# A change to a kernel

A Trainium2 kernel in raw Bass. Each change is traced through the code before it is run; then its result is given, and at the end why.

## The inputs

From the reference program:

~~~python
D_MODEL = 2048
BATCH = 1
SEQ = 256
DEPTH = 1
DEC_BATCH = 8
DEC_SEQ = 8
PAST_LEN = 1024
PAGE_SIZE = 128
HEAD_DIM = 64
RW_WIDTH = D_MODEL // 2
RW_HEADS = RW_WIDTH // HEAD_DIM
AT_WIDTH = D_MODEL - RW_WIDTH
AT_HEADS = AT_WIDTH // HEAD_DIM
MIX_WIDTH = RW_WIDTH + AT_WIDTH
DECAY_LORA = 64
ICLR_LORA = 64
GATE_LORA = 128
GN_EPS = 64e-5
IDX_HEADS = 16
IDX_DIM = 64
TOPK_MAX = 256
Q_BLOCK = 128
N_BUCKETS = 32
MAX_DISTANCE = 128
MEM_TOKENS = 256
X_HEADS = 4
X_HEAD_DIM = 128
X_WIDTH = X_HEADS * X_HEAD_DIM
N_GROUPS = 4
EXPERTS_PER_GROUP = 8
N_EXPERTS = N_GROUPS * EXPERTS_PER_GROUP
TOP_K_EXPERT = 2
D_EXPERT = 512
MOE_BLOCK = 64
NORM_EPS = 1e-6
RW_SPLITS = [RW_WIDTH, 2 * RW_WIDTH, 3 * RW_WIDTH, 3 * RW_WIDTH + DECAY_LORA, 3 * RW_WIDTH + DECAY_LORA + ICLR_LORA]
RW_PROJ = 3 * RW_WIDTH + DECAY_LORA + ICLR_LORA + GATE_LORA
AT_PROJ = 3 * AT_WIDTH + IDX_HEADS * IDX_DIM + IDX_DIM + IDX_HEADS
PROJ_WIDTH = RW_PROJ + AT_PROJ
~~~

The reference program's inputs, by name, type and shape:

~~~text
x_prompt: float32 [1, 256, 2048]
x_sample: float32 [8, 8, 2048]
mem_prompt: float32 [1, 256, 2048]
cache_k: float32 [1, 80, 128, 16, 64]
cache_v: float32 [1, 80, 128, 16, 64]
cache_idx_k: float32 [1, 80, 128, 64]
page_table: int32 [8, 8]
state_wkv: float32 [1, 8, 16, 64, 64]
state_shift: float32 [1, 8, 3328]
cache_mem_k: float32 [1, 8, 256, 4, 128]
cache_mem_v: float32 [1, 8, 256, 4, 128]
g_mix: float32 [1, 2048]
w_in: float32 [1, 2048, 7504]
mu_shift: float32 [1, 3328]
rw_w0: float32 [1, 1024]
rw_w2: float32 [1, 64, 1024]
rw_a0: float32 [1, 1024]
rw_a2: float32 [1, 64, 1024]
rw_g2: float32 [1, 128, 1024]
rw_kk: float32 [1, 1024]
rw_ka: float32 [1, 1024]
rw_rk: float32 [1, 16, 64]
rw_ln_g: float32 [1, 1024]
rw_ln_b: float32 [1, 1024]
w_out: float32 [1, 2048, 2048]
g_cross: float32 [1, 2048]
g_mem: float32 [1, 2048]
w_cq: float32 [1, 2048, 512]
w_ck: float32 [1, 2048, 512]
w_cv: float32 [1, 2048, 512]
w_co: float32 [1, 512, 2048]
g_ffn: float32 [1, 2048]
w_rg: float32 [1, 2048, 4]
b_rg: float32 [1, 4]
w_re: float32 [1, 2048, 32]
b_re: float32 [1, 32]
w_e1: float32 [1, 32, 2048, 512]
w_e3: float32 [1, 32, 2048, 512]
w_e2: float32 [1, 32, 512, 2048]
rel_bias: float32 [32, 16]
g_final: float32 [2048]
~~~

## The kernel

This version passes the check below. Parts that the changes do not touch are left out, as marked.

~~~python
from contextlib import ExitStack
import numpy as np
import concourse.bass as bass
from concourse import mybir
F32 = mybir.dt.float32
I32 = mybir.dt.int32
ALU = mybir.AluOpType
ACT = mybir.ActivationFunctionType
AXX = mybir.AxisListType.X
P = 128
D = 2048
KT = D // P
SP_, SS = 256, 64
TOK = SP_ + SS
DB, T = 8, 8
# ... lines 16 to 22 left out
ATT = 33
# ... lines 24 to 27 left out
PAST, PAGE, NPG = 1024, 128, 8
KEYS = PAST + SS
# ... lines 30 to 107 left out
def build(nc, I, O, C):
    st = ExitStack()
    with st:
        def keep(name, shape, dt=F32):
            return st.enter_context(nc.sbuf_tensor(name, shape, dt))
        sems = Semaphores(nc, st)
        sem, pool_dma_sem = sems.new, sems.of_pool_dma
        bank = [st.enter_context(nc.psum_tensor(f"bank{i}", [P, 512], F32)) for i in range(8)]
        cm = keep("cm", [P, CONSTS["c_main"].shape[1]])
        cw = lambda n: cm[:, CW[n][0]:CW[n][0] + CW[n][1]]
        prm = keep("prm", [P, 2, P])
        pcol = lambda n: prm[:, PRM[n][0] // P, PRM[n][0] % P:PRM[n][0] % P + PRM[n][1]]
        fr = keep("fr", [P, RWT, TOK])
        ph = (nc, pool_dma_sem, sem, bank, cm, cw, pcol, prm, fr)
        rev_d = nc.dram_tensor("rev_d", (NH, REV), F32, kind="Internal").ap()
        tp_d = nc.dram_tensor("tp_d", (NH, P, 3 * P), F32, kind="Internal").ap()
        bs_d = nc.dram_tensor("bs_d", (NH, T, KEYS), F32, kind="Internal").ap()
        ao_d = nc.dram_tensor("ao_d", (P, HP, TOK), F32, kind="Internal").ap()
        with ExitStack() as tmp:
            al = lambda n, s, d=F32: tmp.enter_context(nc.sbuf_tensor(n, s, d))
            S = {"vts": al("vts", [SS, AT]), "cd": al("cd", [P, CONSTS["c_dsa"].shape[1]]), "qn": al("qn", [P, HP, SS]), "kn": al("kn", [P, HP, SS]),
                 "pti": al("pti", [1, DB * NPG], I32), "nms": al("nms", [SS, KEYS]), "aos": al("aos", [P, HP, SS]), "ss": al("ss", [P, DB, RWT])}
            S["ht"] = al("ht", [P, KT, TOK])
            wproj = al("w", [P, 2, KT, PCH])
            with ExitStack() as tmp1:
# ... lines 133 to 138 stand in the diff
                sems.clear()
                dsa_select(ph, I, O, pj, S)
                sems.clear()
                dsa_prompt(ph, I, O, pj, tp_d, ao_d, S)
                sems.clear()
            sample_attention(ph, I, O, pj, bs_d, ao_d, S)
            sems.clear()
        with ExitStack() as tmp:
            al = lambda n, s, d=F32: tmp.enter_context(nc.sbuf_tensor(n, s, d))
            R = {"t": [al(f"t{i}", [P, HP, TOK])[:, :, :] for i in range(1, 7)] + [al("ar", [P, 2, HP, TOK])]}
            R["al"] = al
            rwkv_prepare(ph, I, O, C, R)
            sems.clear()
            rwkv_core(ph, I, O, R)
            sems.clear()
            rwkv_finish(ph, I, O, C, ao_d, R)
            sems.clear()
        x1 = keep("x1", [P, 3, D])
        with ExitStack() as tmp:
            al = lambda n, s, d=F32: tmp.enter_context(nc.sbuf_tensor(n, s, d))
            S = {"x1": x1, "mk": al("mk", [P, 2, XW]), "mv": al("mv", [P, 2, XW]), "mkt": al("mkt", [P, XH, MEM]), "qt": al("qt", [P, XH, TOK])}
            mix_out(ph, I, O, S)
            sems.clear()
            cross(ph, I, O, S)
            sems.clear()
        with ExitStack() as tmp:
            al = lambda n, s, d=F32: tmp.enter_context(nc.sbuf_tensor(n, s, d))
            S = {"x1": x1, "hn": al("hn", [P, 3, D]), "cmo": al("cmo", [P, CONSTS["c_moe"].shape[1]]), "c_moe": C["c_moe"],
                 "gates": al("gates", [P, 3, NE]), "slot": al("slot", [P, 3, NE]), "rounds": al("rounds", [P, 1], I32),
                 "w": al("wexp", [P, RING, 2, 4 * DE]), "s_w": [sems.lasting(f"wexp_in{i}") for i in range(RING)]}
            route(ph, I, S)
            sems.clear()
            experts(ph, I, S)
            sems.clear()
            finish(ph, I, O, S)
class Semaphores:
# ... lines 175 to 180 left out
    def lasting(self, name):
        return self.kept.enter_context(self.nc.semaphore(name))
# ... lines 183 to 200 left out
    nc, pool_dma_sem, sem, bank, cm, cw, pcol, prm, fr = ph
# ... lines 202 to 235 left out
                g = 4 * t + q
                if g >= 2:
                    e.wait_ge(tpr, g - 1)
                for a in range(4):
                    k = 4 * q + a
                    ins = e.transpose(bank[tb[q % 2]][:, a * m:(a + 1) * m], out[:m, t, k * P:(k + 1) * P],
                                      cw("ident")[:m, :m])
                ins.then_inc(tpm, 1)
    return act, dve, pe, (tpr, 4 * n)
PCH = 256
IQ0, K0, V0, Q0 = 1, 9, 17, 25
FILL_SELECT, FILL_PROMPT = KT * (ATT - K0), 96
class Projection:
    def __init__(self, sems, bank, w, ht, fa, fr, win):
        self.bank, self.w, self.ht, self.win = bank, w, ht, win
        self.s_w = [sems.lasting("win0_in"), sems.lasting("win1_in")]
        self.made, self.taken = sems.lasting("f_made"), sems.lasting("f_taken")
        self.pe_at, self.act_at, self.sp_at = 0, 0, 0
        at_tiles = [32] + list(range(24, 32)) + list(range(8, 24)) + list(range(8))
        self.n = ATT + RWT
        self.dst = [fa[:80, 32, :]] + [fa[:, i, :] for i in at_tiles[1:]] + [fr[:, i, :] for i in range(RWT)]
# ... lines 257 to 263 stand in the diff
            c = self.sp_at
            if c >= 2:
                sp.wait_ge(self.made, max(n for n in range(self.n) if self.chunk[n] == c - 2) + 1)
            col, width = self.cols[c]
            sp.dma_start(self.w[:, c % 2, :, 0:width], self.win[:, :, col:col + width]).then_inc(self.s_w[c % 2], 16)
            self.sp_at += 1
    def multiply(self, e, count):
        for _ in range(count):
            n, k = divmod(self.pe_at, KT)
            c, width = self.chunk[n], self.width[n]
            j = P * (n - self.chunk.index(c))
            if k == 0:
                e.wait_ge(self.s_w[c % 2], 16 * (c // 2 + 1))
                same = [m for m in range(n) if self.bank_no[m] == self.bank_no[n]]
                if same:
                    e.wait_ge(self.taken, same[-1] + 1)
            ins = e.matmul(self.bank[self.bank_no[n]][:width, 0:TOK], self.w[:, c % 2, k, j:j + width], self.ht[:, k, :],
                           start=(k == 0), stop=(k == KT - 1))
            if k == KT - 1:
                ins.then_inc(self.made, 1)
            self.pe_at += 1
    def take(self, a, upto):
        while self.act_at < min(upto, self.n):
            n = self.act_at
            a.wait_ge(self.made, n + 1)
            a.activation(self.dst[n], self.bank[self.bank_no[n]][:self.width[n], 0:TOK], ACT.Copy).then_inc(self.taken, 1)
            self.act_at += 1
def project(ph, I, C, pj, rev_d, tp_d, bs_d, S):
    nc, pool_dma_sem, sem, bank, cm, cw, pcol, prm, fr = ph
    ht, ss, cd, pti, ki, ci = S["ht"], S["ss"], S["cd"], S["pti"], S["ki"], I["cache_idx_k"][0]
    frf = fr[:, :, :].rearrange("p n c -> p (n c)")
    junk, bk, rv = frf[:, 0:D], frf[0:32, D:D + REV], frf[0:NH, 0:REV]
    with ExitStack() as tmp:
        al = lambda n, s, d=F32: tmp.enter_context(nc.sbuf_tensor(n, s, d))
        x = al("x", [P, 3, D])
        stats = al("stats", [P, 4, 3])
        prin = al("prin", [P, 2, P])
        ssin = al("ssin", [104, 2, P])
        rb = al("rb", [32, NH])
    s_ss, ss_turned, ss_done = sem("state_shift_in"), sem("ss_turned"), sem("ss_copied")
# ... lines 304 to 310 stand in the diff
    def load_params(eng, names, s_):
        for name in names:
            r0, k = PRM[name]
            src = (I[name][0] if name != "rw_rk" else I[name][0].rearrange("h d -> (h d)")).rearrange("(r p) -> r p", p=P)
            eng.dma_start(prin[r0 % P:r0 % P + k, r0 // P, :], src).then_inc(s_, 16)
    names = list(PRM)
    by_pool, by_act = names[0::2], names[1::2]
    def params_in(eng):
        eng.wait_ge(s_prin[0], 16 * len(by_pool))
        eng.wait_ge(s_prin[1], 16 * len(by_act))
    with nc.Block() as block:
        @block.sync
        def _(sp):
            for t, (t0, m) in enumerate(TILES):
                src = I["x_prompt"][0] if t < 2 else I["x_sample"].rearrange("b t d -> (b t) d")
                sp.dma_start(x[:m, t, :], src[t0 % SP_:t0 % SP_ + m, :]).then_inc(s_x[t], 16)
                if t == 0:
                    sp.dma_start(cm[:, :], C["c_main"]).then_inc(s_c, 16)
            src = I["state_shift"][0].rearrange("b (c p) -> (b c) p", p=P)
            for g in range(2):
                sp.dma_start(ssin[:, g, :], src[104 * g:104 * g + 104, :]).then_inc(s_ss, 16)
            params_in(sp)
            pj.load(sp, 2)
            sp.dma_start(bk, C["c_bkt"]).then_inc(s_bk, 16)
# ... lines 335 to 345 stand in the diff
            sp.dma_start(tp_d, bass.AP(rev_d.tensor, PAST + T - 1 - P, [[REV, NH], [-1, P], [1, 3 * P]])).then_inc(s_rv, 16)
            L = PAST + T - 1
            sp.dma_start(bs_d[:, :, 0:PAST], bass.AP(rev_d.tensor, T - 1, [[REV, NH], [-1, T], [1, PAST]])).then_inc(s_rv, 16)
# ... lines 349 to 355 stand in the diff
        def _(g):
            load_params(g, by_pool, s_prin[0])
            g.wait_ge(s_prin[0], 16 * len(by_pool))
        @block.scalar
        def _(a):
            load_params(a, by_act, s_prin[1])
            act_n(a)
            for i in range(3):
                pj.take(a, i + 1)
                a.wait_ge(rv_made, i + 1)
                a.activation(rv[:, 512 * i:512 * i + 512], bank[5][:NH, :], ACT.Copy).then_inc(rv_read, 1)
            pj.take(a, K0)
        @block.vector
        def _(v):
            for g, r in enumerate(PRM_GROUPS):
                v.wait_ge(s_prt, 2)
                v.tensor_copy(prm[:, g, 0:r], bank[5][:, g * P:g * P + r]).then_inc(s_prm, 1)
            v.wait_ge(s_prm, 2)
            dve_n(v)
            v.wait_ge(ss_turned, 2)
            v.tensor_copy(ss[:, :, :], bank[4][:, 0:208].rearrange("p (b c) -> p b c", b=DB)).then_inc(ss_done, 1)
        @block.tensor
        def _(e):
# ... lines 379 to 388 left out
            for i in range(3):
                pj.multiply(e, KT)
                if i == 0:
                    e.wait_ge(s_bk, 32)
                else:
                    e.wait_ge(rv_read, i)
                e.matmul(bank[5][:NH, :], rb[:, :], bk[:, 512 * i:512 * i + 512], start=True, stop=True).then_inc(rv_made, 1)
            pj.multiply(e, KT * (K0 - 3))
# ... lines 397 to 400 left out
def rwkv_prepare(ph, I, O, C, R):
    nc, pool_dma_sem, sem, bank, cm, cw, pcol, prm, fr = ph
# ... lines 403 to 419 left out
    with nc.Block() as block:
# ... lines 421 to 465 left out
        def _(a):
            a.activation(fr[0:64, 24, :], fr[0:64, 24, :], ACT.Tanh).then_inc(squashed, 1)
            a.activation(fr[:, 25, :], fr[:, 25, :], ACT.Sigmoid).then_inc(squashed, 1)
            def take(n, dst, func, bias=0.0):
                a.wait_ge(z_made, n + 1)
                a.activation(dst, bank[n % 4][:, 0:TOK], func, **({} if func == ACT.Copy else {"bias": bias})).then_inc(z_read, 1)
            for j in range(8):
                take(j, t1[:, j, :], ACT.Sigmoid, pcol("rw_w0")[:, j:j + 1])
            for j in range(8):
                take(8 + j, t2[:, j, :], ACT.Sigmoid, pcol("rw_a0")[:, j:j + 1])
            a.wait_ge(ns_made, 1)
            a.activation(nr[:, :], bank[4][0:NH, 0:TOK], ACT.Sqrt).then_inc(nr_root, 1)
            for j in range(8):
                take(16 + j, t6[:, j, :], ACT.Copy)
# ... lines 480 to 485 left out
            for j in range(8):
                take(24 + j, fr[:, j, :], ACT.Copy)
# ... lines 488 to 517 left out
def rwkv_core(ph, I, O, R):
    nc, pool_dma_sem, sem, bank, cm, cw, pcol, prm, fr = ph
# ... lines 520 to 568 left out
    def parts(gi, place):
# ... lines 570 to 573 left out
        if ti == 2:
            if odd:
                yield "step", gi - 1, c
            else:
                if c:
                    yield "export", gi - 1, c - 1
                yield "load", gi - 1, c
# ... lines 581 to 584 left out
    with nc.Block() as block:
# ... lines 586 to 662 left out
        def _(v):
            d = chain_of(v, cch)
            n = {"step": 0, "ready": 0, "load": 0, "export": 0}
# ... lines 666 to 668 left out
            def chain(gi, place):
                for part, cg, c in parts(gi, place):
# ... lines 671 to 677 left out
                    if part == "load" or (ti == 0 and c == 0):
                        if n["export"]:
                            v.wait_ge(so_turned, n["export"])
                        if part == "load":
                            n["load"] += 1
                            v.wait_ge(si_turned, n["load"])
# ... lines 684 to 688 left out
                    if part == "load":
# ... lines 690 to 743 left out
        def _(e):
            n = {"step": 0, "ready": 0, "load": 0, "export": 0}
            half = lambda z, h: z[HD * (h % 2):HD * (h % 2) + HD]
            def chain(gi, place):
                for part, cg, c in parts(gi, place):
# ... lines 749 to 762 left out
                    if part == "load":
                        nb = n["load"]
# ... lines 765 to 769 left out
                        n["load"] += 1
# ... lines 771 to 864 left out
    nc, pool_dma_sem, sem, bank, cm, cw, pcol, prm, fr = ph
# ... lines 866 to 920 left out
def dsa_select(ph, I, O, pj, S):
    nc, pool_dma_sem, sem, bank, cm, cw, pcol, prm, fr = ph
    fa, ik2, vtp, vts, ikw, nm, cd, iqs, wts, ki, nms = [S[n] for n in ("fa", "ik2", "vtp", "vts", "ikw", "nm", "cd", "iqs", "wts", "ki", "nms")]
    frf = fr[:, 0:13, :].rearrange("p n c -> p (n c)")
    kd = frf[:, 0:2048].rearrange("p (i n a d) -> p i n a d", i=2, n=NPG, a=2)
# ... lines 926 to 928 left out
    with ExitStack() as tmp:
        al = lambda n, s, d=F32: tmp.enter_context(nc.sbuf_tensor(n, s, d))
        rl = al("rl", [P, 2, SP_])
        acc = al("acc", [P, 2, SP_])
        m8 = al("m8", [P, 8])
        need = al("need", [P, 1])
        wsc = al("wsc", [P, 2, NH])
        rln = al("srln", [P, DB, SS])
        sc = al("ssc", [SS, KEYS])
        turns = al("turns", [P, 2, KEYS])
        cum = al("cum", [P, KEYS])
        one = al("one", [P, 1])
    s_ik = sem("ik_doubled")
    ikw_made, ikw_read, kt_made, kt_read, s_kv = sem("ikw_turned"), sem("ikw_read"), sem("kv_turned"), sem("kv_read"), [sem(f"kv_out{t}") for t in range(3)]
    dot_made, relu_done, acc_done, dch, wt_made = sem("dots_made"), sem("relu_done"), sem("acc_done"), sem("sel_chain"), sem("wt_made")
    iqs_ready, wts_ready = sem("iqs_ready"), sem("wts_ready")
    kd_done, kit_made, kit_read, sdot_made, srelu_done, sc_made, sc_read = [sem("s_" + n) for n in (
        "dup", "ki_turned", "ki_taken", "dots", "relu", "scores", "scores_read")]
    new_dots, new_relu, new_made = sem("s_new_dots"), sem("s_new_relu"), sem("s_new_scores")
    groups = []
    for t, (t0, m) in enumerate(TILES):
        groups += [(t, t0, m, 8 + 4 * i, "k", 4 * i) for i in range(2)] + [(t, t0, m, 16 + 4 * i, "v", 4 * i) for i in range(2)]
# ... lines 951 to 957 stand in the diff
            for i in range(2):
                sp.dma_start(ik2[64 * i:64 * i + 64, :], fa[0:64, 32, :]).then_inc(s_ik, 16)
            sp.wait_ge(ikw_read, 3)
            for t, (t0, m) in enumerate(TILES):
                o_ = O["ik_p"][0, 0] if t < 2 else O["ik_s"][0].rearrange("b s d -> (b s) d")
                sp.dma_start(o_[t0 % SP_:t0 % SP_ + m, :], ikw[:m, t, 0:HD]).then_inc(s_kv[t], 16)
            pj.load(sp, 17)
            for t, (t0, m) in enumerate(TILES):
                for i, n in enumerate("kv"):
                    sp.wait_ge(kt_read, 4 * t + 2 * i + 2)
                    o_ = (O[n + "_p"][0, 0].rearrange("s h d -> s (h d)") if t < 2 else O[n + "_s"][0].rearrange("b s h d -> (b s) (h d)"))
                    src = ktok[:m, t % 2, :] if n == "k" else vtp[:, t, :] if t < 2 else vts[:, :]
                    sp.dma_start(o_[t0 % SP_:t0 % SP_ + m, :], src).then_inc(s_kv[t], 16)
            pj.load(sp, 19)
            for t in range(3):
                sp.wait_ge(s_kv[t], 48)
        @block.gpsimd
        def _(g):
            for b in range(DB):
                if b >= 2:
                    g.wait_ge(kit_made, 2 * (b - 1))
                g.tensor_copy(kd[:, b % 2, :, :, :], ki[:, b, :, :].unsqueeze(2).to_broadcast([P, NPG, 2, HD])).then_inc(kd_done, 1)
        @block.tensor
        def _(e):
# ... lines 982 to 987 stand in the diff
                nk = P * (qt + 1)
                r = slice(HD * (h % 2), HD * (h % 2) + HD)
                if n >= 4:
                    e.wait_ge(relu_done, n - 3)
                e.matmul(bank[n % 4][:, 0:nk], fa[r, 24 + h // 2, P * qt:P * qt + P], ik2[r, 0:nk], start=True, stop=True).then_inc(dot_made, 1)
                pj.multiply(e, 1)
            e.wait_ge(relu_done, len(units))
            e.wait_ge(iqs_ready, 1)
            for b in range(DB):
                ins = e.matmul(bank[4][:, SS * b:SS * b + SS], spread_q(b), ik2[:, SP_:], start=True, stop=True)
            ins.then_inc(new_dots, 1)
            def turn(b):
                e.wait_ge(kd_done, b + 1)
                for i in range(2):
                    if b:
                        e.wait_ge(kit_read, 2 * (b - 1) + i + 1)
                    for n in range(4):
                        ins = e.transpose(bank[i][:, n * P:(n + 1) * P], kd[:, b % 2, 4 * i + n, :, :].rearrange("p a d -> p (a d)"), cw("ident"))
                    ins.then_inc(kit_made, 1)
            def weigh(b):
                for i in range(2):
# ... lines 1009 to 1013 left out
            for b in range(DB):
# ... lines 1015 to 1021 left out
                pj.multiply(e, 4)
# ... lines 1023 to 1025 left out
                        e.wait_ge(srelu_done, 2 * (b - 1) + i + 1)
                    e.matmul(bank[2 + i][:, :], spread_q(b), kit[:, i, :], start=True, stop=True).then_inc(sdot_made, 1)
                pj.multiply(e, 4)
                weigh(b)
            pj.multiply(e, KT * (Q0 - tail))
            e.wait_ge(pj.taken, Q0)
            for g, (t, t0, m, c, kind, o) in enumerate(groups):
                if g >= 2:
                    e.wait_ge(kt_read, g - 1)
                for i in range(4):
                    ins = e.transpose(bank[g % 2][:m, i * P:(i + 1) * P], fa[:, c + i, t0:t0 + m], cw("ident"))
                ins.then_inc(kt_made, 1)
                pj.multiply(e, 10)
            pj.multiply(e, KT * ATT - pj.pe_at)
        @block.scalar
        def _(a):
            for t, (t0, m) in enumerate(TILES):
                a.wait_ge(ikw_made, t + 1)
                a.activation(ikw[:m, t, :], bank[t][:m, 0:80], ACT.Copy).then_inc(ikw_read, 1)
            for n, (qt, h) in enumerate(units):
                nk = P * (qt + 1)
                a.wait_ge(dot_made, n + 1)
# ... lines 1048 to 1057 stand in the diff
                    if b:
                        a.wait_ge(sdot_made, 2 * (b - 1) + i + 1)
                    a.activation(kit[:, i, :], bank[i][:, :], ACT.Copy).then_inc(kit_read, 1)
            take(0)
            for b in range(DB):
                for i, (c0, c1) in enumerate(cols):
                    a.wait_ge(sdot_made, 2 * b + i + 1)
                    if b:
                        a.wait_ge(sc_made, b)
# ... lines 1067 to 1073 stand in the diff
                if kind == "k":
                    if t == 2 and o == 0:
                        a.wait_ge(s_kv[0], 48)
                    dst = ktok[:m, t % 2, o * P:o * P + 512]
                else:
                    dst = vtp[:, t, o * P:o * P + 512] if t < 2 else vts[:, o * P:o * P + 512]
                a.activation(dst, bank[g % 2][:m, :], ACT.Copy).then_inc(kt_read, 1)
                pj.take(a, Q0 + 10 * g // KT)
            pj.take(a, ATT)
        @block.vector
        def _(v):
            d = chain_of(v, dch)
            d(v.memset(one[:, :], 1.0))
            d(v.memset(wts[:, :], 0.0))
            d(v.memset(acc[:, :, :], 0.0))
            v.wait_ge(ikw_read, 3)
            d(v.tensor_scalar(wsc[:, :, :], ikw[:, 0:2, HD:HD + NH], IDXW, None, ALU.mult))
            def accumulate(n):
                qt, h = units[n]
                nk = P * (qt + 1)
                v.wait_ge(relu_done, n + 1)
                v.scalar_tensor_tensor(acc[:, qt, 0:nk], rl[:, n % 2, 0:nk], wsc[:, qt, h:h + 1], acc[:, qt, 0:nk], ALU.mult, ALU.add).then_inc(acc_done, 1)
# ... lines 1096 to 1110 left out
            for qt in range(2):
# ... lines 1112 to 1115 left out
                for r in range(top_turns(TOPK_P)):
                    top_turn(v, d, r, scp, turns, m8, TOPK_P, nk, P)
                top_mask(v, d, scp, m8, turns[:, 0, 0:nk], turns[:, 1, 0:nk], cum[:, 0:nk], one[:, 0:1].to_broadcast([P, nk]), need, TOPK_P, nm[:, qt, 0:nk], P)
# ... lines 1119 to 1125 left out
            for r in range(top_turns(TOPK_S)):
                top_turn(v, d, r, sc[:, :], turns, m8, TOPK_S, KEYS, SS)
            top_mask(v, d, sc[:, :], m8, turns[0:SS, 0, :], turns[0:SS, 1, :], cum[0:SS, :], one[0:SS, 0:1].to_broadcast([SS, KEYS]), need, TOPK_S, nms[:, :], SS)
# ... lines 1129 to 1148 left out
def dsa_prompt(ph, I, O, pj, tp_d, ao_d, S):
    nc, pool_dma_sem, sem, bank, cm, cw, pcol, prm, fr = ph
    fa, vt, nm, ao = S["fa"], S["vtp"], S["nm"], S["aop"]
    with ExitStack() as tmp:
        al = lambda n, s, d=F32: tmp.enter_context(nc.sbuf_tensor(n, s, d))
        bp = al("bp", [P, 2, 2, SP_])
        lg = al("lg", [P, 2, 2, SP_])
        pt = al("pt", [P, 2, 4, P])
        sm = al("sm", [P, 3, 2, 2])
    s_bp, s_ao = [sem("bias_in0"), sem("bias_in1")], sem("prompt_attention_out")
    bm_done, qk_made, lg_done, mx_done, ex_done, rc_done = [sem("p_" + n) for n in ("bm", "qk", "logits", "max", "exp", "recip")]
    nrm, pt_made, pt_read, o_made, o_read, qkn_done = [sem("p_" + n) for n in ("norm", "turned", "taken", "o", "o_read", "sample_qk_kept")]
    units = [(qt, hp) for qt in range(2) for hp in range(HP)]
    fill = FILL_PROMPT // len(units) // 2
    def normalize(g, n):
        nk = P * (units[n][0] + 1)
        g.wait_ge(rc_done, n + 1)
        g.tensor_tensor(lg[:, n % 2, :, 0:nk], lg[:, n % 2, :, 0:nk], sm[:, 2, n % 2, :].unsqueeze(2).to_broadcast([P, 2, nk]), ALU.mult).then_inc(nrm, 1)
    def take(a, n):
        qt, hp = units[n]
        a.wait_ge(pt_made, n + 1)
        a.activation(pt[:, n % 2, :, :].rearrange("p (h j) q -> p h j q", h=2)[:, :, 0:qt + 1, :],
                     bank[4][:, :].rearrange("p (h j q) -> p h j q", h=2, j=2)[:, :, 0:qt + 1, :], ACT.Copy).then_inc(pt_read, 1)
        a.wait_ge(o_made, n + 1)
        a.activation(ao[:, hp, P * qt:P * qt + P], bank[6][:, 0:P], ACT.Copy).then_inc(o_read, 1)
# ... lines 1174 to 1179 stand in the diff
                    sp.wait_ge(lg_done, 2 * (n - 1))
                src = tp_d[2 * hp:2 * hp + 2, :, P * (1 - qt):P * (1 - qt) + nk].rearrange("h p s -> p h s")
                sp.dma_start(bp[:, n % 2, :, 0:nk], src).then_inc(s_bp[n % 2], 16)
                pj.load(sp, 19 + 2 * max(0, n - 1) * fill // KT // 2)
            pj.load(sp, 19 + FILL_PROMPT // KT // 2)
            sp.wait_ge(o_read, len(units))
            sp.dma_start(ao_d[:, :, 0:SP_], ao[:, :, :]).then_inc(s_ao, 16)
            sp.wait_ge(s_ao, 16)
        @block.gpsimd
        def _(g):
            for n, (qt, hp) in enumerate(units):
                nk = P * (qt + 1)
                g.wait_ge(s_bp[n % 2], 16 * (n // 2 + 1))
                g.tensor_tensor(bp[:, n % 2, :, 0:nk], bp[:, n % 2, :, 0:nk], nm[:, qt, 0:nk].unsqueeze(1).to_broadcast([P, 2, nk]), ALU.add).then_inc(bm_done, 1)
                if n:
                    normalize(g, n - 1)
            normalize(g, len(units) - 1)
        @block.tensor
        def _(e):
            def qk(n):
                qt, hp = units[n]
# ... lines 1201 to 1207 left out
            for n, (qt, hp) in enumerate(units):
                if n + 1 < len(units):
                    qk(n + 1)
                pj.multiply(e, fill)
# ... lines 1212 to 1218 left out
                pj.multiply(e, fill)
# ... lines 1220 to 1228 left out
        def _(a):
            for n, (qt, hp) in enumerate(units):
# ... lines 1231 to 1235 left out
                if n:
                    take(a, n - 1)
                pj.take(a, ATT + 2 * n * fill // KT)
            take(a, len(units) - 1)
            pj.take(a, ATT + FILL_PROMPT // KT)
# ... lines 1241 to 1258 left out
def load_page(sp, I, pti, dst, src, i):
    page = sp.value_load(pti[0:1, i:i + 1], min_val=0, max_val=I["cache_k"].shape[1] - 1)
    return sp.dma_start(dst, src[bass.DynSlice(page, 1), :, :].squeeze(0))
KEY_COLS = [(0, 512), (512, 1024), (1024, KEYS)]
def sample_attention(ph, I, O, pj, bs_d, ao_d, S):
    nc, pool_dma_sem, sem, bank, cm, cw, pcol, prm, fr = ph
    vts, cd, qn, kn, pti, nms, ao, ss = [S[n] for n in ("vts", "cd", "qn", "kn", "pti", "nms", "aos", "ss")]
    VPN = 4
    with ExitStack() as tmp:
        al = lambda n, s, d=F32: tmp.enter_context(nc.sbuf_tensor(n, s, d))
        kp, vp = al("kp", [P, NPG, AT]), al("vp", [P, VPN, AT])
# ... lines 1270 to 1272 left out
        ktr = al("ktr", [P, HP, 512])
        bs = al("bs", [P, KEYS])
        om = al("som", [P, 2 * P])
        lg = al("slg", [P, KEYS])
        lgn = al("slgn", [P, SS])
        pt = al("spt", [P, 9, P])
        sm = al("ssm", [P, 4])
    shw = cd[0:104, 0:3 * P].rearrange("p (g c) -> p g c", g=3)
    s_bs, s_ao, qs_zero = sem("sample_bias_in"), sem("attention_out"), sem("a_q_zero")
    sho_ready, sho_turned, sho_sb, s_sho, shift_ch = [sem(n) for n in (
        "shift_rows_ready", "shift_rows_turned", "shift_rows_copied", "shift_rows_out", "shift_chain")]
    SHG = [(0, 26), (26, 104), (130, 104)]
    s_k = [sem(f"k_pages_in{i}") for i in range(2)]
    s_v = [sem(f"v_pages_in{i}") for i in range(2)]
    ck = I["cache_k"][0].rearrange("n p h d -> n p (h d)")
    cv = I["cache_v"][0].rearrange("n p h d -> n p (h d)")
    cols = KEY_COLS[0:2]
    ktr_made, ktr_read, qs_ready, qk_grp, new_made, new_kept = [sem("a_" + n) for n in ("k_turned", "k_taken", "q_spread", "qk_group", "new_logits", "new_kept")]
    lg_done, mx_done, ex_done, rc_done, nrm = [sem("a_" + n) for n in ("logits", "max", "exp", "recip", "norm")]
    pt_made, pt_read, o_half, o_made, o_taken, o_turned, o_read = [sem("a_" + n) for n in ("p_turned", "p_taken", "o_half", "o_made", "o_taken", "o_turned", "o_read")]
    HPS = (0, 2, 4, 6, 1, 3, 5, 7)
# ... lines 1294 to 1301 stand in the diff
    with nc.Block() as block:
        @block.sync
        def _(sp):
            def keys(b):
                for i in range(2):
                    if b:
                        sp.wait_ge(ktr_made, 16 * (b - 1) + 8 * i + 8)
                    for n in range(4):
                        load_page(sp, I, pti, kp[:, 4 * i + n, :], ck, NPG * b + 4 * i + n).then_inc(s_k[i], 16)
            def values(b, i):
                for n in range(4):
                    load_page(sp, I, pti, vp[:, n, :], cv, NPG * b + 4 * i + n).then_inc(s_v[i], 16)
            keys(0)
            sp.dma_start(bs[:, :], bs_d.rearrange("h q s -> (h q) s")).then_inc(s_bs, 16)
            values(0, 0)
            keys(1)
            for b in range(DB):
                if b + 2 < DB:
# ... lines 1320 to 1326 stand in the diff
            sp.wait_ge(sho_sb, 3)
            sp.dma_start(O["shift_p"][0, 0].rearrange("(c p) -> c p", p=P), shw[0:26, 0, :]).then_inc(s_sho, 16)
            dst = O["shift_s"][0].rearrange("b (c p) -> (b c) p", p=P)
            for g in range(2):
                sp.dma_start(dst[104 * g:104 * g + 104, :], shw[:, 1 + g, :]).then_inc(s_sho, 16)
            sp.wait_ge(o_read, 4 * DB)
            sp.dma_start(ao_d[:, :, SP_:], ao[:, :, :]).then_inc(s_ao, 16)
            sp.wait_ge(s_ao, 16)
            sp.wait_ge(s_sho, 48)
        @block.tensor
        def _(e):
            def new_logits(b):
                e.wait_ge(qs_ready, 2 * b + 2)
                if b:
                    e.wait_ge(new_kept, b)
                e.matmul(bank[5][:, 0:SS], cdw(cd, "rep")[0:SS, P * b:P * b + P], nms[:, PAST:], start=True, stop=False)
                for y, hp in enumerate(HPS):
                    j = 32 * (y % 4)
                    ins = e.matmul(bank[5][j:j + 32, 0:SS], qs[:, b % 2, hp * P + j:hp * P + j + 32], kn[:, hp, :], start=False, stop=(y >= 4))
                ins.then_inc(new_made, 1)
            def logits(b):
# ... lines 1348 to 1351 left out
                            e.wait_ge(lg_done, 3 * (b - 1) + i + 1)
                        e.matmul(bank[2 + i][:, :], cdw(cd, "rep")[0:SS, P * b:P * b + P], nms[:, 512 * i:512 * i + 512], start=True, stop=False)
                    e.wait_ge(ktr_read, 16 * b + 4 * x + 4)
                    for y in range(4):
                        hp, j = HPS[4 * lo + y], slice(32 * y, 32 * y + 32)
                        ins = e.matmul(bank[2 + i][j, :], qs[:, b % 2, hp * P + 32 * y:hp * P + 32 * y + 32], ktr[:, 4 * lo + y, :],
                                       start=False, stop=(lo == 1))
                    ins.then_inc(qk_grp, 1)
                new_logits(b)
                for turn in range(16):
                    i, y = divmod(turn, 8)
                    g = 16 * b + turn
                    hp = HPS[y]
                    if y == 0:
                        e.wait_ge(s_k[i], 64 * (b + 1))
                    if g >= 2:
                        e.wait_ge(ktr_read, g - 1)
                    for n in range(4):
                        ins = e.transpose(bank[g % 2][:, n * P:(n + 1) * P], kp[:, 4 * i + n, hp * P:(hp + 1) * P], cw("ident"))
                    ins.then_inc(ktr_made, 1)
                    fill(e, FILL_TURN)
# ... lines 1373 to 1382 stand in the diff
                    if 3 * b + c >= 1:
                        e.wait_ge(pt_read, 3 * b + c)
                    for n in range(4 * c, min(4 * c + 4, 9)):
                        w = P if n < 8 else SS
                        ins = e.transpose(bank[5][:w, (n % 4) * P:(n % 4 + 1) * P], lg[:, n * P:n * P + w], cw("ident"))
                    ins.then_inc(pt_made, 1)
                    fill(e, FILL_P)
                if b:
                    e.wait_ge(o_read, 4 * b)
                for n in range(9):
                    w = P if n < 8 else SS
                    if n % 4 == 0:
                        e.wait_ge(pt_read, 3 * b + n // 4 + 1)
                        if n < 8:
                            e.wait_ge(s_v[n // 4], 64 * (b + 1))
                    for j in range(4):
                        rhs = vp[:, n % VPN, 2 * P * j:2 * P * j + 2 * P] if n < 8 else vts[:, 2 * P * j:2 * P * j + 2 * P]
                        ins = e.matmul(bank[7][32 * j:32 * j + 32, 0:2 * P], pt[:w, n, 32 * j:32 * j + 32], rhs, start=(n == 0), stop=(n == 8))
                    if n == 3:
                        ins.then_inc(o_half, 1)
                        fill(e, FILL_O)
                ins.then_inc(o_made, 1)
                e.wait_ge(o_taken, b + 1)
                for c in range(2):
                    ins = e.transpose(bank[7][:, (2 + c) * P:(3 + c) * P], om[:, c * P:(c + 1) * P], cw("ident"))
                ins.then_inc(o_turned, 1)
            pj.multiply(e, KT * pj.n - pj.pe_at)
            e.wait_ge(sho_ready, 7)
            flat = sho[:, :, :].rearrange("p i c -> p (i c)")
            for g, (r0, k) in enumerate(SHG):
                e.transpose(bank[5][:k, g * P:(g + 1) * P], flat[:, r0:r0 + k], cw("ident")).then_inc(sho_turned, 1)
# ... lines 1414 to 1444 stand in the diff
                        r = slice(HD * p_, HD * p_ + HD)
                        a.activation(ao[r, c:8:2, T * b:T * b + T],
                                     bank[7][r, (2 + c) * P:(3 + c) * P].rearrange("p (j x q) -> p j x q", x=4, q=T)[:, :, 2 * c + p_, :], ACT.Copy).then_inc(o_read, 1)
                if b + 1 < DB:
                    exponent(b + 1)
            pj.take(a, pj.n)
            for g, (r0, k) in enumerate(SHG):
                a.wait_ge(sho_turned, 3)
                a.activation(shw[:k, g, :], bank[5][:k, g * P:(g + 1) * P], ACT.Copy).then_inc(sho_sb, 1)
        @block.vector
        def _(v):
            def spread(b):
                if b >= 2:
                    v.wait_ge(qk_grp, 4 * (b - 1))
                for p_ in range(2):
                    r = slice(HD * p_, HD * p_ + HD)
                    v.tensor_copy(qs[r, b % 2, :].rearrange("p (h x) -> p h x", x=144)[:, :, T * p_:T * p_ + T], qn[r, :, T * b:T * b + T]).then_inc(qs_ready, 1)
            def keep_new(b):
                v.wait_ge(new_made, b + 1)
                v.scalar_tensor_tensor(lgn[:, :], bank[5][:, 0:SS], HD ** -0.5, bs[:, PAST:], ALU.mult, ALU.add).then_inc(new_kept, 1)
            d = chain_of(v, shift_ch)
            def shift(g):
                c0 = 4 * g
                n = min(4, RWT - c0)
                v.wait_ge(pj.taken, ATT + c0 + n)
# ... lines 1470 to 1506 left out
    nc, pool_dma_sem, sem, bank, cm, cw, pcol, prm, fr = ph
# ... lines 1508 to 1636 left out
    nc, pool_dma_sem, sem, bank, cm, cw, pcol, prm, fr = ph
# ... lines 1638 to 1828 left out
    nc, pool_dma_sem, sem, bank, cm, cw, pcol, prm, fr = ph
# ... lines 1830 to 1933 left out
def load_expert_unit(sp, I, S, p, u, ahead=0):
# ... lines 1935 to 1952 left out
def experts(ph, I, S):
    nc, pool_dma_sem, sem, bank, cm, cw, pcol, prm, fr = ph
# ... lines 1955 to 1977 left out
    with nc.Block() as block:
        @block.sync
        def _(sp):
            def load(r, p, u, ahead=0):
                sp.wait_ge(w_used, (r * PAIRS + p) * UNITS + (UNITS * ahead + u + 1))
                if u == 8:
                    sp.sem_inc(w2_turn, 1)
                load_expert_unit(sp, I, S, p, u, ahead)
            def rest(r):
                with sp.Fori(0, PAIRS - 1) as p:
                    for u in range(RING, UNITS):
                        load(r, p, u)
                    for u in range(RING):
                        load(r, p, u, 1)
                for u in range(RING, UNITS):
                    load(r, PAIRS - 1, u)
            rest(0)
            rounds_ = number_of_rounds(sp)
            with sp.If(rounds_ > 1):
                with sp.Fori(1, rounds_) as r:
                    for u in range(RING):
                        load(r, 0, u)
# ... lines 2000 to 2142 left out
    nc, pool_dma_sem, sem, bank, cm, cw, pcol, prm, fr = ph
# ... lines 2144 to 2206 left out
~~~

## The check

Each version is built for the chip and then run in the instruction-level simulator with its race detector on. The run must end, and the outputs must be finite and agree with the reference within bounds. A version can fail by a data race, a semaphore race, a deadlock, NaN or inf, wrong values, a read of memory that it has not written, or a refusal by the build. The simulator fills memory that was never written with NaN and refuses most reads of bytes that still belong to an earlier tile.

## Change 1, to the kernel above

~~~diff
--- before.py
+++ after.py
@@ -133,6 +133,7 @@
                 al = lambda n, s, d=F32: tmp1.enter_context(nc.sbuf_tensor(n, s, d))
                 S.update(vtp=al("vtp", [P, 2, AT]), aop=al("aop", [P, HP, SP_]), ik2=al("ik2", [P, TOK]), ikw=al("ikw", [P, 3, 80]), nm=al("nm", [P, 2, SP_]),
                          iqs=al("iqs", [P, DB, HP, 2, T]), wts=al("wts", [P, 576]), fa=al("fa", [P, ATT, TOK]))
+                S["s_rv"] = sems.lasting("bias_rows_out")
                 S["ki"] = fr[:, 13:, :].rearrange("p n c -> p (n c)")[:, 0:DB * NPG * HD].rearrange("p (b n d) -> p b n d", b=DB, n=NPG)
                 pj = Projection(sems, bank, wproj, S["ht"], S["fa"], fr, I["w_in"][0].rearrange("(kt p) n -> p kt n", p=P))
                 project(ph, I, C, pj, rev_d, tp_d, bs_d, S)
@@ -257,7 +258,7 @@
         self.width = [80] + [P] * (self.n - 1)
         self.cols = [(RWP + 4096, 80)] + [(RWP + P * i, PCH) for i in at_tiles[1::2]] + [(P * i, PCH) for i in range(0, RWT, 2)]
         self.chunk = [0] + [1 + (n - 1) // 2 for n in range(1, ATT)] + [17 + (n - ATT) // 2 for n in range(ATT, self.n)]
-        self.bank_no = [n % 4 for n in range(K0)] + [7, 6, 7, 7, 7, 7] + [2 + n % 2 for n in range(15, ATT)]
+        self.bank_no = [n % 4 for n in range(K0)] + [7, 6, 7, 7, 7, 7, 7] + [2 + n % 2 for n in range(16, ATT)]
         self.bank_no += [5 + 2 * (n % 2) for n in range(FILL_PROMPT // KT)] + [4 + 2 * (n % 2) for n in range(RWT - FILL_PROMPT // KT)]
     def load(self, sp, upto):
         while self.sp_at < min(upto, len(self.cols)):
@@ -304,7 +305,7 @@
     s_c, s_x, s_prin = sem("consts_in"), [sem(f"x_in{t}") for t in range(3)], (pool_dma_sem("params_in_pool"), sem("params_in_act"))
     s_prt, s_prm = sem("params_turned"), sem("params_ready")
     s_bk, s_cd, s_pt, s_ki = sem("buckets_in"), sem("dsa_consts_in"), sem("page_table_in"), sem("ki_in")
-    rv_made, rv_read, s_rv = sem("rev_made"), sem("rev_read"), sem("rev_out")
+    rv_made, rv_read, s_rv = sem("rev_made"), sem("rev_read"), S["s_rv"]
     gain = pcol("g_mix")
     act_n, dve_n, pe_n, (tpr, nt) = norm_to_features(
         ph, "mix", x, [m for _, m in TILES], gain, ht, lambda e, t: e.wait_ge(s_x[t], 16), (6, 7), (junk, stats))
@@ -335,11 +336,11 @@
             sp.dma_start(rb[:, :], I["rel_bias"]).then_inc(s_bk, 16)
             sp.dma_start(cd[:, :], C["c_dsa"]).then_inc(s_cd, 16)
             sp.dma_start(pti[:, :], I["page_table"].rearrange("b n -> (b n)").unsqueeze(0)).then_inc(s_pt, 16)
-            pj.load(sp, 4)
             sp.wait_ge(s_pt, 16)
-            for b in range(DB):
-                for n in range(NPG):
-                    load_page(sp, I, pti, ki[:, b, n, :], ci, NPG * b + n).then_inc(s_ki, 16)
+            for c in range(4):
+                for i in range(NPG * DB // 4 * c, NPG * DB // 4 * (c + 1)):
+                    load_page(sp, I, pti, ki[:, i // NPG, i % NPG, :], ci, i).then_inc(s_ki, 16)
+                pj.load(sp, 3 + c)
             sp.wait_ge(rv_read, 3)
             sp.dma_start(rev_d, rv).then_inc(s_rv, 16)
             sp.wait_ge(s_rv, 16)
@@ -349,7 +350,6 @@
             for b in range(DB):
                 sp.dma_start(bs_d[:, :, PAST + T * b:PAST + T * b + T], bass.AP(rev_d.tensor, L, [[REV, NH], [-1, T], [1, T]])).then_inc(s_rv, 16)
             pj.load(sp, 7)
-            sp.wait_ge(s_rv, 16 * (3 + DB))
             sp.wait_ge(s_ki, 16 * NPG * DB)
             sp.wait_ge(s_cd, 16)
         @block.gpsimd
@@ -951,7 +951,7 @@
     units = [(qt, h) for qt in range(2) for h in range(NH)]
     cols = KEY_COLS[0:2]
     spread_q = lambda b: iqs[:, b, :, :, :].rearrange("p h a q -> p (h a q)")
-    tail = K0 + 2 + 4
+    tail = K0 + 3 + 4
     with nc.Block() as block:
         @block.sync
         def _(sp):
@@ -982,6 +982,7 @@
             for t, (t0, m) in enumerate(TILES):
                 e.transpose(bank[t][:m, 0:80], fa[:80, 32, t0:t0 + m], cw("ident")[:80, :80]).then_inc(ikw_made, 1)
             e.matmul(bank[5][:, 0:SS], cdw(cd, "reph")[64:80, :], fa[64:80, 32, SP_:], start=True, stop=True).then_inc(wt_made, 1)
+            pj.multiply(e, KT)
             e.wait_ge(s_ik, 32)
             e.wait_ge(ikw_read, 3)
             for n, (qt, h) in enumerate(units):
@@ -1048,10 +1049,10 @@
                 if n >= 2:
                     a.wait_ge(acc_done, n - 1)
                 a.activation(rl[:, n % 2, 0:nk], bank[n % 4][:, 0:nk], ACT.Relu).then_inc(relu_done, 1)
-                pj.take(a, K0 + n // KT)
+                pj.take(a, K0 + 1 + n // KT)
             a.wait_ge(new_dots, 1)
             a.activation(rln[:, :, :], bank[4][:, :].rearrange("p (b s) -> p b s", b=DB), ACT.Relu).then_inc(new_relu, 1)
-            pj.take(a, K0 + 2)
+            pj.take(a, K0 + 3)
             def take(b):
                 for i in range(2):
                     a.wait_ge(kit_made, 2 * b + i + 1)
@@ -1067,7 +1068,7 @@
                     a.activation(srl[:, c0:c1], bank[2 + i][:, :], ACT.Relu).then_inc(srelu_done, 1)
                 if b + 1 < DB:
                     take(b + 1)
-                pj.take(a, K0 + 2 + (b + 1) // 2)
+                pj.take(a, K0 + 3 + (b + 1) // 2)
             pj.take(a, Q0)
             for g, (t, t0, m, c, kind, o) in enumerate(groups):
                 a.wait_ge(kt_made, g + 1)
@@ -1174,6 +1175,7 @@
     with nc.Block() as block:
         @block.sync
         def _(sp):
+            sp.wait_ge(S["s_rv"], 16 * (3 + DB))
             for n, (qt, hp) in enumerate(units):
                 nk = P * (qt + 1)
                 if n >= 2:
@@ -1294,8 +1296,10 @@
     GROUP_AFTER = {5: 0, 9: 1, 13: 2}
     SHIFTS = {1: (0, 1), 3: (2,), 4: (3,), 5: (4,), 7: (5, 6)}
     first_tile, first_chunk = ATT + FILL_PROMPT // KT, 19 + FILL_PROMPT // KT // 2
-    FILL_TURN, FILL_P, FILL_O = 1, 4, 14
+    FILL_TURN, FILL_P, FILL_O, FILL_START, FILL_END = 1, 3, 10, 24, 16
     FILL_B = 16 * FILL_TURN + 3 * FILL_P + FILL_O
+    at_turns = lambda b: FILL_START + (16 * FILL_TURN + FILL_B * (b - 1) if b else 0)
+    at_p = lambda b: FILL_START + 16 * FILL_TURN + FILL_B * b + (16 * FILL_TURN if b + 1 < DB else FILL_END)
     tiles_by = lambda products: first_tile + max(0, products) // KT
     def fill(e, count):
         pj.multiply(e, min(count, KT * pj.n - pj.pe_at))
@@ -1320,7 +1324,7 @@
                     keys(b + 2)
                 sp.wait_ge(o_half, b + 1)
                 values(b, 1)
-                pj.load(sp, first_chunk + (tiles_by(16 * FILL_TURN + FILL_B * (b + 1)) - first_tile) // 2)
+                pj.load(sp, first_chunk + (tiles_by(at_p(b) + 3 * FILL_P + FILL_O) - first_tile) // 2)
                 if b + 1 < DB:
                     sp.wait_ge(o_made, b + 1)
                     values(b + 1, 0)
@@ -1373,10 +1377,13 @@
                     if turn in GROUP_AFTER:
                         group(GROUP_AFTER[turn])
                 group(3)
+            fill(e, FILL_START)
             logits(0)
             for b in range(DB):
                 if b + 1 < DB:
                     logits(b + 1)
+                else:
+                    fill(e, FILL_END)
                 e.wait_ge(nrm, b + 1)
                 e.wait_ge(new_kept, min(b + 2, DB))
                 for c in range(3):
@@ -1414,31 +1421,28 @@
         @block.scalar
         def _(a):
             def take_keys(b):
-                base = 0 if b == 0 else 16 * FILL_TURN + FILL_B * (b - 1)
                 for g in range(16 * b, 16 * b + 16):
                     a.wait_ge(ktr_made, g + 1)
                     if g % 4 == 0 and g >= 8:
                         a.wait_ge(qk_grp, g // 4 - 1)
                     a.activation(ktr[:, g % 8, :], bank[g % 2][:, :], ACT.Copy).then_inc(ktr_read, 1)
-                    pj.take(a, tiles_by(base + FILL_TURN * (g % 16)))
+                    pj.take(a, tiles_by(at_turns(b) + FILL_TURN * (g % 16)))
             def exponent(b):
                 a.wait_ge(mx_done, b + 1)
                 a.activation(lg[:, :], lg[:, :], ACT.Exp, bias=sm[:, 0:1], accum_out=sm[:, 1:2]).then_inc(ex_done, 1)
             take_keys(0)
             exponent(0)
             for b in range(DB):
-                base = 16 * FILL_TURN + FILL_B * b
-                turns = 16 * FILL_TURN if b + 1 < DB else 0
                 if b + 1 < DB:
                     take_keys(b + 1)
                 for c in range(3):
                     a.wait_ge(pt_made, 3 * b + c + 1)
                     n, w = (4, P) if c < 2 else (1, SS)
                     a.activation(pt[:w, 4 * c:4 * c + n, :], bank[5][:w, 0:n * P].rearrange("p (n q) -> p n q", n=n), ACT.Copy).then_inc(pt_read, 1)
-                    pj.take(a, tiles_by(base + turns + FILL_P * c))
+                    pj.take(a, tiles_by(at_p(b) + FILL_P * c))
                 a.wait_ge(o_made, b + 1)
                 a.activation(om[:, :], bank[7][:, 0:2 * P], ACT.Copy).then_inc(o_taken, 1)
-                pj.take(a, tiles_by(base + turns + FILL_B - 16 * FILL_TURN))
+                pj.take(a, tiles_by(at_p(b) + 3 * FILL_P + FILL_O))
                 a.wait_ge(o_turned, b + 1)
                 for p_ in range(2):
                     for c in range(2):
~~~

### Trace

1. The hunks in order.
 - Build: `S["s_rv"]` becomes a lasting semaphore.
 - `bank_no`: tile 15 moves from bank 3 to bank 7.
 - `project`: `s_rv` is the lasting one. The 64 page loads into `ki` are split into four groups, with `pj.load(sp, 3 + c)` after each. The wait for 16 * 11 on `s_rv` goes.
 - `dsa_select`: `tail` is 16 instead of 15. PE multiplies one tile before the dots, and the ACT `take` limits rise by one.
 - `dsa_prompt`: SP first waits for `s_rv` at 16 * 11.
 - `sample_attention`: `FILL_P` 4→3, `FILL_O` 14→10, new `FILL_START` 24 and `FILL_END` 16, new helpers `at_turns` and `at_p`, and changed limits for `pj.load` and `pj.take`.

2. Sizes. `RWT` = 3328/128 = 26, so `pj.n` = 33 + 26 = 59. `bank_no` holds 9 + 7 + 17 = 33 entries, then 6 + 20 = 26, total 59. Chunk 0 is tile 0, chunks 1 to 16 are tiles 1 to 32, and chunk 17 + (n-33)//2 holds each later tile. The lengths close.

3. Does the split page loop cover all pages? With 64//4 = 16, c=0 gives i = 0..15, c=2 gives 32..47 and c=3 gives 48..63. The destination is `ki[:, i // NPG, i % NPG, :]`, the same mapping as before. The wait `16 * NPG * DB` = 1024 still counts 64 loads. `ki` begins at column 13 * 320 = 4160 of `fr`. `junk` ends at 2048 and `bk` ends at 2048 + 1536 = 3584, so earlier page writes meet neither. `value_load` still follows `sp.wait_ge(s_pt, 16)`.

4. Can the interleaved weight loads block SP in `project`? Chunk 2 waits `made` ≥ 1, chunk 3 waits 3, chunk 4 waits 5 and chunk 5 waits 7. The last load, `pj.load(sp, 7)`, waits 9. PE makes tiles 0 to 8 in this phase. Its reverse matmuls need `s_bk` 32, issued earlier on SP, and `rv_read`, which ACT supplies. None of these needs `rev_d`. This closes.

5. Moved wait on `s_rv`. Increments: `rev_d` 16, `tp_d` 16, `bs_d` main 16, eight tails 128, together 176 = 16 * (3 + 8). The wait at 16 has only the `rev_d` transfer issued, so no other increment can meet it. It also protects `rv` and orders the later reads of `rev_d`. The Trainium skill's DMA page (DMA: Bandwidth & Descriptors) says only the full increment means the data landed; 176 is the full sum of all eleven. SP waits for it before its first read of `tp_d`, and the `bs_d` read in `sample_attention` is issued by SP later still. `sems.clear()` lies between; its body is left out, but `s_rv` is created by `lasting`, as are `made` and `taken`, which must persist across the same clears. This closes as far as printed.

6. `dsa_select`, tile 9 before the dots. It needs chunk 5, `s_w[1]` ≥ 48, issued in `project`. It writes bank 7, while the PE work just before it uses banks 0 to 2 and 5, and the dots after it banks 0 to 3. ACT takes it at unit 0 by `pj.take(a, K0 + 1 + n // KT)`. Tile 10 (bank 6) ends after unit 15 and is taken at unit 16. Tile 11 (bank 7) needs `taken` ≥ 10, met at unit 0, and is taken by `pj.take(a, K0 + 3)`.

7. The sample loop there. Eight trips of 4 + 4 products make 64, tiles 12 to 15, all on bank 7. Tile 12 needs `taken` ≥ 12, met before `take(0)`; tile 13 needs 13, met at the end of ACT trip b=1, when (b+1)//2 = 1. After trip 7 ACT has reached 16. Then KT * (25 - 16) multiplies tiles 16 to 24, ending at 25 * 16 as before. Tile 16 begins on bank 2 where tile 15 used to begin on bank 3. Both banks' last ReLU reads are presumably waited for in `weigh(7)`, whose body is left out; no verdict is drawn from it.

8. The new fill schedule. PE enters `sample_attention` after tiles 0 to 38: 33 * 16 + 96 = 624 products. Remaining: 20 tiles = 320. Now `FILL_B` = 16 + 9 + 10 = 35. PE issues 24 + 16, then 35 per trip for eight trips: 40 + 280 = 320. `at_turns(0)` = 24 and `at_turns(1)` = 40 match the PE position. `at_p(0)` = 24 + 16 + 16 = 56, and `at_p(7)` = 40 + 245 + 16 = 301 match as well. ACT's limits therefore do not ask for unmade tiles by their own arithmetic.

9. Are the weights there when PE wants them? The last load in `dsa_prompt` is `pj.load(sp, 19 + FILL_PROMPT // KT // 2)` = `load(22)`, chunks 0 to 21. Chunk 20 holds tiles 39 and 40, chunk 21 holds tiles 41 and 42. So 4 tiles, 64 products, can run in `sample_attention` before another load.
 SP in `sample_attention` issues `keys(0)`, the bias, `values(0, 0)` and `keys(1)`. Trip b=0 then does `keys(2)`, `sp.wait_ge(o_half, b + 1)`, `values(b, 1)`, and only then `pj.load(...)`. Chunk 22 is thus behind `o_half` ≥ 1.

10. PE products before its first `o_half` increment: `fill(e, FILL_START)` 24; `logits(0)` 16, total 40; `logits(1)` 16, total 56; then `fill(e, FILL_P)` after c=0, total 59, after c=1, total 62, after c=2, total 65. The increment `ins.then_inc(o_half, 1)` comes later, at n == 3 of the value matmuls. The 65th product has `pe_at` = 624 + 64 = 688 = 43 * 16, hence tile 43, k = 0, chunk 17 + 10//2 = 22.
 `multiply` there does `e.wait_ge(self.s_w[c % 2], 16 * (c // 2 + 1))`, that is `s_w[0]` ≥ 192. The even chunks loaded are 0, 2, ..., 20, eleven of them, value 176. PE waits for chunk 22; SP waits for `o_half` from PE.

11. Could something else release it? `made` for chunk 20 does not matter, since SP never reaches the load. Only `Projection.load` increments `s_w`, and no other engine calls it in this phase. The min in `fill` caps only at 59 tiles. Under the old constants the count before `o_half` was 16 + 16 + 3 * 4 = 44, under 64, so the model agrees with the passing kernel. A hidden fill inside the omitted group lines could only raise 65. The cycle stands.

12. Weighing. The page order, the moved `s_rv` wait and the bank shift close on the printed lines. The start fill exceeds the loaded weights by exactly one product, on every schedule: PE blocks on `s_w[0]` ≥ 192 while SP blocks on `o_half` ≥ 1. The forecast is a deadlock in the first trip of `sample_attention`.

Verdict before the run: it deadlocks (chance of passing: 3 in 100).

### Result

The version deadlocked.

~~~text
DeadlockException: Deadlock detected!
simulate(): machine quiescent with 24 timeline(s) still parked — deadlock:
  core 0 I-4037: parked on SemWait { wait: SyncWait { sync_type: semaphore, id: 194, ant_name: Some("a_o_half"), wait_mode: sem_ge_imm, wait_value: Some(1), wait_reg: None }, receive_overhead_ns: 0 }
  core 0 I-5800: parked on SemWait { wait: SyncWait { sync_type: semaphore, id: 101, ant_name: Some("win0_in"), wait_mode: sem_ge_imm, wait_value: Some(192), wait_reg: None }, receive_overhead_ns: 12 }
  core 0 I-7337: parked on SemWait { wait: SyncWait { sync_type: semaphore, id: 195, ant_name: Some("a_o_made"), wait_mode: sem_ge_imm, wait_value: Some(1), wait_reg: None }, receive_overhead_ns: 8 }
  core 0 I-7742: parked on SemWait { wait: SyncWait { sync_type: semaphore, id: 185, ant_name: Some("a_new_logits"), wait_mode: sem_ge_imm, wait_value: Some(3), wait_reg: None }, receive_overhead_ns: 7 }
[cut]
~~~

## Trying a fix

Steps 9 and 10 found it: PE stops at `win0_in` ≥ 192, chunk 22 for its 65th product, while SP stops at `a_o_half` ≥ 1 before the load. With these fills kept, one chunk must be issued ahead of that wait; placing it after `keys(1)` keeps `FILL_START` at 24.

~~~diff
--- before.py
+++ after.py
@@ -1320,4 +1320,5 @@
             values(0, 0)
             keys(1)
+            pj.load(sp, first_chunk + 1)
             for b in range(DB):
                 if b + 2 < DB:
~~~

Chunk 22 waits for `made` ≥ 41, 32 products; PE has 39 when `keys(1)` passes its last wait. Later trips reach 100, 135, 170, 205, 240 and 275 products before `o_half`, under the loaded 128, 160, 192, 224, 256 and 288. Each slot is freed in time. The left-out place of `shift` on VectorE, which waits for `taken`, is the main risk; the old 310 products before the last `nrm` suggest it follows that step. Chance of passing: 90 in 100.

The patched version passed the check.

The run confirms, in the simulator, that one chunk ahead of the `o_half` wait ends the deadlock and that the later trips finish; the patched version was not run on a chip. The patch cures the fault: PE's wait for weights stays and SP now issues them in time. It gives up no part of the change. The load could also stand in trip 0 between `keys(b + 2)` and `sp.wait_ge(o_half, b + 1)`. The place of `shift` was a guess at left-out lines. The count above leaves out trip 7, which reaches 310 products before its `o_half` increment, under the loaded 320.

## Why change 1 failed

The rule comes from the code: PE cannot start a projection tile until SP has loaded its chunk, so the loads issued before an SP wait have to cover all products that PE issues before it raises that semaphore. `dsa_prompt` leaves 64 products covered for `sample_attention`. The passing kernel asked for 16 + 16 + 3 * 4 = 44 there, and that margin protected these lines.

On a chip. It would hang too (not run): these are real semaphore waits, and the Trainium skill's page on debugging hangs lists unsatisfiable waits as a cause.

The trace in hindsight. The forecast was right. Steps 9 to 11 decided it.

Two statements in step 12 are false. One is "The start fill exceeds the loaded weights by exactly one product": `FILL_START` is 24; it is the sum before `o_half`, 65, that exceeds 64. The other is that the bank shift closes on the printed lines: step 7 had found that this rests on the left-out body of `weigh`.

Step 11 allowed for fills in hidden group lines. They were not needed for the stall, since the printed fills alone pass the covered products. The patched version's pass supports, in the simulator, the closures of the page split, the moved `s_rv` wait and the bank shift, and with the last the reading that step 7 left open at `weigh(7)`. No run tested any of these alone.

To carry over. When fill work is added or moved ahead of a semaphore that the loading queue waits on, count the products issued before that increment and compare them with what the loads already issued before that wait cover.
